# A change to a kernel

A Trainium2 kernel in Tile. Each change is traced through the code before it is run; then its result is given, and at the end why.

## The inputs

From the reference program:

~~~python
D_MODEL = 1024
BATCH = 1
SEQ = 512
DEPTH = 2
DEC_BATCH = 8
DEC_SEQ = 8
PAST_LEN = 4096
PAGE_SIZE = 128
N_META = 16
N_MIXERS = 2
N_LAYERS_A = (DEPTH + 1) // 2
N_LAYERS_B = DEPTH // 2
S5_WIDTH = D_MODEL
S5_GROUP = 16
S5_GROUPS = S5_WIDTH // S5_GROUP
S5_STATE = 64
RG_WIDTH = D_MODEL
RG_BLOCKS = 4
RG_BLOCK = RG_WIDTH // RG_BLOCKS
RG_CONV = 4
RG_C = 8.0
FF_WIDTH = 2816
FF_CONV = 3
DN_ALPHA = (2 * DEPTH) ** 0.25
DN_BETA = (8 * DEPTH) ** -0.25
LN_EPS = 1e-5
kernel_name = "s5_rglru_convffn_deepnorm_meta_step"
~~~

The reference program's inputs, by name, type and shape:

~~~text
x_prompt: float32 [1, 512, 1024]
x_sample: float32 [8, 8, 1024]
state_s5_re: float32 [1, 8, 64, 64]
state_s5_im: float32 [1, 8, 64, 64]
state_rg_h: float32 [1, 8, 1024]
state_rg_conv: float32 [1, 8, 3, 1024]
state_ffn_conv: float32 [2, 8, 2, 5632]
meta_tokens: float32 [16, 1024]
s5_w_in: float32 [1, 1024, 1024]
s5_lam_re: float32 [1, 64, 64]
s5_lam_im: float32 [1, 64, 64]
s5_log_step: float32 [1, 64]
s5_b_re: float32 [1, 64, 64, 16]
s5_b_im: float32 [1, 64, 64, 16]
s5_c_re: float32 [1, 64, 16, 64]
s5_c_im: float32 [1, 64, 16, 64]
s5_d: float32 [1, 1024]
s5_w_out: float32 [1, 1024, 2048]
rg_w_in: float32 [1, 1024, 2048]
rg_conv_w: float32 [1, 4, 1024]
rg_conv_b: float32 [1, 1024]
rg_w_gates: float32 [1, 4, 256, 512]
rg_b_gates: float32 [1, 2048]
rg_lam: float32 [1, 1024]
rg_w_out: float32 [1, 1024, 1024]
ffn_w_up: float32 [2, 1024, 5632]
ffn_conv_w: float32 [2, 3, 5632]
ffn_conv_b: float32 [2, 5632]
ffn_w_down: float32 [2, 2816, 1024]
ln_g: float32 [2, 2, 1024]
ln_b: float32 [2, 2, 1024]
~~~

## The kernel

This version passes the check below. Parts that the changes do not touch are left out, as marked.

~~~python
import math
from contextlib import ExitStack
import concourse.bass as bass
import concourse.tile as tile
from concourse import mybir
from concourse.masks import make_identity
F32 = mybir.dt.float32
F32R = mybir.dt.float32r
I32 = mybir.dt.int32
AF = mybir.ActivationFunctionType
ALU = mybir.AluOpType
P = 128
NT = 592
TP = 528
HALF = 296
C0 = 216
DM = 8
FT = 22
NP = 32
CH = 8
# ... lines 21 to 23 left out
EPS = 1e-5
MAGIC = 1.5 * 2.0 ** 23
GROUPS = ((0, 8), (8, 15), (15, 22))
AHEAD = (8, 15)
NQ = 4
# ... lines 29 to 36 stand in the diff
SM_COLS = dict(fcw=(0, 264), fcb=(264, 352), rcw=(352, 384), rcb=(384, 392), bg=(392, 408), lam=(408, 416),
               lng=(416, 448), lnb=(448, 480), h0=(480, 544), rhist=(544, 736))
SM_N = 736
def ffn_keys(l):
    keys = []
    up = lambda q: [("up", l, q), ("up", l, q + FT)]
    done = 0
    for g, (k0, k1) in enumerate(GROUPS):
# ... lines 45 to 56 left out
def trunk(tc, x, xn, s5p, s5bc, smp, fhist, w5i, w5o, wri, wrg, wro, wup, wdn, o_y, o_s5, o_rgh, o_rgc, o_ffc):
    nc = tc.nc
    V, G, A, T = nc.vector, nc.gpsimd, nc.scalar, nc.tensor
    with ExitStack() as ctx:
        cst = ctx.enter_context(tc.tile_pool(name="cst", bufs=1))
        wp = ctx.enter_context(tc.tile_pool(name="wp", bufs=1))
# ... lines 63 to 75 stand in the diff
                return w5i[key[1]], 8
            if kind == "s5out":
                return w5o[key[1]], 8
            if kind == "rgin":
                return wri[key[1]], 8
# ... lines 81 to 93 left out
        at = {"load": 0, "hi": 0, "conv": 0, "get": 0}
        def load(to):
            while at["load"] < min(to, len(keys)):
                src, kk = source(keys[at["load"]])
                t = wp.tile([P, 8, P], F32, tag="wraw", name="wraw", bufs=3)
                nc.sync.dma_start(t[:, 0:kk, :], src)
                raw[at["load"]] = (t, kk)
                at["load"] += 1
        def convert_hi(to):
            while at["hi"] < min(to, len(keys)):
                t, kk = raw[at["hi"]]
                hi = wp.tile([P, 8, P], F32R, tag="whi", name="whi", bufs=4)
                A.activation(hi[:, 0:kk, :], t[:, 0:kk, :], AF.Copy)
                ready[at["hi"]] = [hi, None]
                at["hi"] += 1
        def convert_lo(to, eng=V):
            while at["conv"] < min(to, len(keys)):
                t, kk = raw.pop(at["conv"])
                hi = ready[at["conv"]][0]
                lo = wp.tile([P, 8, P], F32R, tag="wlo", name="wlo", bufs=4)
                eng.tensor_tensor(lo[:, 0:kk, :], t[:, 0:kk, :], hi[:, 0:kk, :].bitcast(F32), op=ALU.subtract)
                ready[at["conv"]][1] = lo
                at["conv"] += 1
# ... lines 117 to 121 left out
        def weights(key, ahead=True, eng=V):
            i = at["get"]
            assert keys[i] == key, (keys[i], key)
            at["get"] += 1
            if ahead:
                pump(i + 5, i + 3, eng)
            return ready.pop(i)
        def mm3(out, w, k, xh, xl, start, stop):
            hi, lo = w
# ... lines 131 to 133 left out
        def part(ps, w, srcs, cols, k0=0, k1=None, first=True, last=True, wk=0):
            k1 = len(srcs) if k1 is None else k1
            into(ps[:, C0 + cols[0]:C0 + cols[1]], w, srcs, cols, k0, k1, first, last, wk)
        def into(out, w, srcs, cols, k0, k1, first, last, wk=0):
            c0, c1 = cols
# ... lines 139 to 141 left out
        def split(src, hi, lo, scols=slice(0, NT)):
# ... lines 143 to 148 left out
        sm = cst.tile([P, SM_N], F32, name="sm")
        smc = lambda n: sm[:, SM_COLS[n][0]:SM_COLS[n][1]]
# ... lines 151 to 153 left out
        rcb, bg, lam = smc("rcb"), smc("bg"), smc("lam")
        lng = smc("lng").rearrange("p (i m) -> p i m", m=DM)
        lnb = smc("lnb").rearrange("p (i m) -> p i m", m=DM)
        h0 = smc("h0").rearrange("p (m s) -> p m s", s=8)
# ... lines 158 to 186 stand in the diff
        def glu_part(m, h, k1, ahead=True):
            if m not in GW:
                GW[m] = (weights(("s5out", m), ahead), weights(("s5out", m + DM), ahead))
            ps, k0 = GL.pop((m, h), None) or (psum(), 0)
            c0, c1 = FULL[h]
            for i, w in enumerate(GW[m]):
                for k in range(k0, k1):
                    mm3(ps[:, 512 * i:512 * i + HALF], w, k, GY[k][0][:, c0:c1], GY[k][1][:, c0:c1], k == 0, k == DM - 1)
            GL[m, h] = ps, k1
# ... lines 196 to 202 stand in the diff
            bB = s5.tile([P, DM, 2, NQ * 16], F32, name="bB")
            col = lambda n: sp0[:, S5_COLS[n][0]:S5_COLS[n][1]]
            lre, lim, ls, dsk = col("lre"), col("lim"), col("ls"), col("dsk")
            sb = s5.tile([P, 2 * CH - 1, 16], F32, name="lagsb")
            G.memset(sb[:, 0:CH - 1, :], 0.0)
            diag = s5.tile([P, 16], F32, name="diag")
            G.tensor_copy(diag, ident[:, 0:16])
# ... lines 210 to 214 left out
            sel_a, sel_b = (s5.tile([P, NQ, 16, CH], F32, name=f"sel{n}") for n in range(2))
            for n in range(4):
                rows = slice(32 * n, 32 * n + 32)
                G.tensor_copy(sel_a[rows], ident[rows, rows].rearrange("p (i j) -> p i j", i=NQ)[:, :, None, :].to_broadcast(
                    [32, NQ, 16, CH]))
            for n in range(2):
                rows = slice(64 * n, 64 * n + 64)
                G.tensor_copy(sel_b[rows], ident[rows, rows].rearrange("p (i h) -> p i h", i=NQ)[:, :, :, None].to_broadcast(
                    [64, NQ, 16, CH]))
            apr, api, nai = (s5.tile([P, NP, CH + 1], F32, name=f"ap{n}") for n in range(3))
            G.memset(apr[:, :, 0:1], 1.0)
            G.memset(api[:, :, 0:1], 0.0)
# ... lines 227 to 338 stand in the diff
                t = wide()
                t1, t2 = (t[:, i, 0:64 * n].rearrange("p (q i h) -> p q i h", q=n, h=16) for i in range(2))
                qv = [v[:, NQ * a0:NQ * a1].rearrange("p (q i) -> p q i", i=NQ)[:, :, :, None].to_broadcast(shape)
                      for v in (qr, qi)]
                br, bi = (bB[:, a0:a1, a].rearrange("p q (i h) -> p q i h", h=16) for a in range(2))
                for (a, b, op), r in zip(((br, bi, ALU.subtract), (bi, br, ALU.add)), range(2)):
                    V.tensor_tensor(t1, a, qv[0], op=ALU.mult)
                    V.tensor_tensor(t2, b, qv[1], op=ALU.mult)
                    V.tensor_tensor(bb[:, a0:a1, r], t1, t2, op=op)
            sm8 = s5.tile([P, 2, NP, 8], F32, name="sm8")
            m8b = m8[:, :, None].to_broadcast([P, NP, 8])
            hold = s5.tile([P, NP, 2, 9], F32, name="hold")
            sxt = [s5.tile([P, 2, NQ, NK + 1], F32, name=f"sx{b}") for b in range(2)]
            for t in sxt:
                G.memset(t[:, :, :, 0:1], 0.0)
            U, XW, CC, BST, VV, BT, TOE = {}, {}, {}, {}, {}, {}, {}
# ... lines 355 to 377 stand in the diff
            def phases(a):
                n2 = 2 * NQ
                ph = s5.tile([P, NK, n2], I32, tag="ph", name="ph")
                V.tensor_copy(ph[:, 0, :], ph8[:, n2 * a:n2 * a + n2])
                n = 1
                while n < KP:
                    w = min(n, KP - n)
                    V.tensor_tensor(ph[:, n:n + w, :], ph[:, 0:w, :], ph[:, n - 1:n, :].to_broadcast([P, w, n2]),
                                    op=ALU.add)
                    n += w
                V.tensor_copy(ph[:, KP:NK, :], ph[:, 0:1, :].to_broadcast([P, NK - KP, n2]))
                pc = s5.tile([P, NK, n2], I32, tag="t", name="pc", bufs=4)
                V.tensor_tensor(pc.rearrange("p k q -> p (k q)"), ph.rearrange("p k q -> p (k q)"),
                                quarter.to_broadcast([P, NK * n2]), op=ALU.add)
                PH[a] = ph, pc
            def tables(a):
                for t, c in zip(PH.pop(a), (HALF, 0)):
                    for i in range(2):
                        A.activation(RES[2 * a + i][:, c:c + HALF].rearrange("p (q k) -> p q k", q=NQ),
                                     t[:, :, NQ * i:NQ * i + NQ].rearrange("p k i -> p i k"), AF.Sin,
                                     scale=2 * math.pi / 2.0 ** 32)
            def fetch_c(q):
                CC[q] = s5.tile([P, 256], F32, tag="bc", name="bc", bufs=2)
                nc.sync.dma_start(CC[q], s5bc[q, :, 128:384])
            def assemble(q):
                cc = CC[q].rearrange("p (a i g h) -> p a i g h", a=2, g=2, h=16)
                c = s5.tile([P, 2, NQ, 16], F32, tag="cq", name="cq", bufs=2)
                bst = bsts[q % 2]
                for g in range(2):
                    rows = slice(64 * g, 64 * g + 64)
                    A.activation(c[rows, 0], cc[rows, g, :, g, :], AF.Copy)
                    A.activation(c[rows, 1], cc[rows, 1 - g, :, g, :], AF.Copy, scale=-1.0)
                    for r in range(2):
# ... lines 411 to 417 stand in the diff
                A.activation(dst, pt[:, 0:n * P].rearrange("p (n s) -> p n s", n=n), AF.Copy)
            def turn_b(a0, a1):
# ... lines 420 to 445 stand in the diff
                sh = [P, NQ, CH, 16]
                for m, (a, b) in enumerate(((0, apr), (1, api), (0, nai), (1, apr))):
                    G.tensor_tensor(v[:, m], c[:, a, :, None, :].to_broadcast(sh),
# ... lines 449 to 455 stand in the diff
                for n in range(4):
                    for i in range(NQ):
                        T.matmul(pl[32 * i:32 * i + 32, 16:P], bst[:, n // 2, i, :],
                                 v[:, n, i, 0:CH - 1, :].rearrange("p d h -> p (d h)"), start=n == 0, stop=n == 3)
                BST[q] = pl
            def windows(q):
                pl = BST.pop(q)
                A.activation(sb[:, CH:2 * CH - 1, :].rearrange("p d h -> p (d h)"), pl[:, 16:P], AF.Copy)
# ... lines 464 to 466 left out
                src = bass.AP(tensor=sb.tensor, offset=sb.offset, ap=[sb.ap[0], [16, CH], [1, P]])
                nc.sync.dma_start(TOE[q].rearrange("g (h j) c -> (g h) j c", j=CH), src)
            def fetch_lags(q):
                lagged = s5.tile([P, NG, P], F32, tag="lagged", name="lagged", bufs=2)
                nc.sync.dma_start(lagged, TOE[q].rearrange("g p c -> p g c"))
                TOE[q] = lagged
            def decays(q):
                d0 = s5.tile([P, NQ, NK], F32, tag="d0", name="d0")
                A.activation(d0, m8[:, NQ * q:NQ * q + NQ, None].to_broadcast([P, NQ, NK]), AF.Copy)
                G.memset(d0[:, :, 0:1], 0.0)
                G.memset(d0[:, :, KP:NK], 0.0)
# ... lines 478 to 493 stand in the diff
                cs_ = RES[q].rearrange("p (a t) -> p a t", a=2)
                a, b = (v[:, None, :].to_broadcast(both) for v in ST.pop(q))
                m1, m2 = wide(), wide()
                V.tensor_tensor(m1, a, cs_, op=ALU.mult)
                V.tensor_tensor(m2, b, cs_, op=ALU.mult)
                V.tensor_tensor(m1[:, 0], m1[:, 0], m2[:, 1], op=ALU.add)
                V.tensor_tensor(m1[:, 1], m2[:, 0], m1[:, 1], op=ALU.subtract)
                v = m1.rearrange("p a (q k) -> p a q k", q=NQ)[:, :, :, KP:NK]
# ... lines 502 to 506 left out
            def turned(q):
# ... lines 508 to 513 left out
                quad = lambda t: t.rearrange("p (q k) -> p q k", q=NQ)
                V.tensor_tensor(sx[:, 0, :, 1:NK + 1], quad(m2[:, 0]), quad(m3[:, 1]), op=ALU.subtract)
                V.tensor_tensor(sx[:, 1, :, 1:NK + 1], quad(m2[:, 1]), quad(m3[:, 0]), op=ALU.add)
            def ends(q):
                sx, n = sxt[q % 2], slice(NQ * q, NQ * q + NQ)
                A.activation(hold[:, n].rearrange("p n r s -> p r n s"), sx[:, :, :, KP:NK + 1], AF.Copy)
                A.activation(sx[:, :, :, KP:NK], sp1[:, :, n, :], AF.Copy)
# ... lines 521 to 547 stand in the diff
            def residual(m0, m1):
                for m in range(m0, m1):
                    nc.sync.dma_start(RES[m], xn[m])
            def split_gy(q, eng=V):
                GY[q] = hlpair()
                gy = RES[q].rearrange("p (j k) -> p k j", j=CH)
# ... lines 554 to 666 stand in the diff
            return [(wk.tile([P, NT], F32R, tag="hb", name="hi", bufs=16),
                     wk.tile([P, NT], F32R, tag="hb", name="lo", bufs=16)) for _ in range(DM)]
        def stat(tag):
            return wk.tile([P, NT], F32, tag=tag, name=tag)
        class Norm:
            def __init__(self, i, scale=1.0):
                self.i, self.eps = i, scale * EPS
# ... lines 674 to 765 left out
        def skewed(ms, prod, evac, norm, cols, hl, nxt, n, cuts, plan, slots=None, out=None, tail=4):
# ... lines 767 to 837 left out
        def whole(slots, m, cols):
            ps = psum()
# ... lines 840 to 848 left out
        def glu_prod(m, h, k0, k1, ahead=True):
            if (m, h) == (1, 0):
                pump(16, 14)
            glu_part(m, h, k1, ahead)
        def glu_evac(m, h):
            ps = GL.pop((m, h))[0]
            cs_ = slice(HALF * h, HALF * h + HALF)
            t = tmp()
            A.activation(t[:, cs_], ps[:, 512:512 + HALF], AF.Tanh, scale=0.5)
# ... lines 858 to 865 stand in the diff
                        {"late": lambda: (A.activation(scr, scr, AF.Tanh), convert_hi(at["conv"] + 2)),
                         0: [lambda: convert_lo(at["hi"], G)], 1: [0], 3: [1],
                         5: [lambda: convert(at["conv"] + 1, G)]}, tail=2)
        def ffn(l, *args):
            with tc.tile_pool(name=f"ff{l}", bufs=1) as fp:
                return ffn_in(fp, l, *args)
        def ffn_in(fp, l, HL, u0, d0, i_norm, hl_out, opened, nxt, out):
# ... lines 873 to 878 left out
            th = fp.tile([P, 2 * FT, 8], F32, name="th")
# ... lines 880 to 886 left out
            def conv(m):
                ps, _ = ups.pop(m)
# ... lines 889 to 975 left out
        V.tensor_tensor(uu, al, lam, op=ALU.min)
        _, uu = expm1(wk, uu, [P, DM], "sp")
        A.activation(l1, uu, AF.Ln, bias=1.0)
        V.tensor_scalar(e1, l1, -1.0, None, op0=ALU.mult)
        ey, _ = expm1(wk, e1, [P, DM], "spn")
        sp2, sp4 = sc("sp2", DM), sc("sp4", DM)
        V.scalar_tensor_tensor(uu, ey, 1.0, uu, op0=ALU.add, op1=ALU.mult)
        V.tensor_tensor(uu, uu, ey, op=ALU.add)
        V.tensor_tensor(l1, l1, uu, op=ALU.add)
        V.tensor_scalar(al, al, 0.0, None, op0=ALU.max)
        V.tensor_tensor(l1, l1, al, op=ALU.add)
        V.tensor_scalar(sp2, l1, 2.0, None, op0=ALU.mult)
        V.tensor_scalar(sp4, l1, -4.0, None, op0=ALU.mult)
        bgh = sc("bgh", 2 * DM)
        V.tensor_scalar(bgh, bg, 0.5, None, op0=ALU.mult)
# ... lines 991 to 994 left out
        G.tensor_tensor(hc, rh, wb(0, 3), op=ALU.mult)
# ... lines 996 to 1002 left out
        rg = rgs.enter_context(tc.tile_pool(name="rg", bufs=1))
        YH, XC, GT = [], {}, {}
# ... lines 1005 to 1092 left out
        held, slots = {}, {}
        def ro_prod(m, h, k0, k1, ahead=True):
# ... lines 1095 to 1144 left out
    s5p = np.concatenate([
        state(a["s5_lam_re"][0]), state(a["s5_lam_im"][0]),
        state(np.repeat(a["s5_log_step"][0][:, None], 64, 1)), dsk,
        state(s0[0]), state(s0[1]), stacked(*s0).reshape(P, -1)], 1)
# ... lines 1149 to 1153 left out
    s5bc = np.concatenate([b, c], 2)
# ... lines 1155 to 1158 left out
    smp = np.concatenate([
        flat(chan(a["ffn_conv_w"]).transpose(0, 1, 3, 2)),
        flat(chan(a["ffn_conv_b"])),
        flat(chan(a["rg_conv_w"][0]).transpose(0, 2, 1)),
        flat(chan(a["rg_conv_b"][0])), flat(chan(a["rg_b_gates"][0])), flat(chan(a["rg_lam"][0])),
        flat(chan(a["ln_g"])), flat(chan(a["ln_b"])),
# ... lines 1165 to 1177 left out
    arrays, args = {}, []
# ... lines 1179 to 1183 left out
        args.append(nc.dram_tensor(n, s, F32, kind="ExternalOutput").ap())
# ... lines 1185 to 1188 left out
    s5 = r["o_s5"].reshape(2, 64, 2 * NP, 9).transpose(0, 3, 2, 1)
# ... lines 1190 to 1196 left out
~~~

## The check

Each version is built for the chip and then run in the instruction-level simulator with its race detector on. The run must end, and the outputs must be finite and agree with the reference within bounds. A version can fail by a data race, a semaphore race, a deadlock, NaN or inf, wrong values, a read of memory that it has not written, or a refusal by the build. The simulator fills memory that was never written with NaN and refuses most reads of bytes that still belong to an earlier tile. Tile gives a tile its slot at its first write; tiles of one tag take their slots in the order in which the code first writes them, while other ready work may be reordered; a deadlock over slots is found when the kernel is built. The race detector takes semaphore waits and drains, with what follows from them, as order. Queue order serves between TensorE's matmuls and transposes, except in the row-tile case below; on another engine it does not order a compute instruction's write after an earlier compute instruction's read, whatever the distance. It also counts as data races, when nothing orders them, two engines on one PSUM bank and 32-partition quadrant, reads included; two matmuls from different row tiles of one tiling mode into one bank and quadrant; and two Pool instructions in which different Q7 cores both read or both write the same 16 partitions, the cores being counted from each operand's start partition. A wait on an engine's compute instruction covers its earlier compute instructions. Most reads of SBUF or PSUM bytes last written under another tensor's name are refused, padding included.

## Change 1, to the kernel above

~~~diff
--- before.py
+++ after.py
@@ -29,8 +29,7 @@
 NG = 2 * NQ
 SHARED = (2, 5, 7)
 CENTER = 4
-PJ0 = 3
-YPROJ = (1,)
+PJ0 = 5
 S5_COLS = dict(lre=(0, 32), lim=(32, 64), ls=(64, 96), dsk=(96, 104), sre=(104, 360), sim=(360, 616),
                sst=(616, 1128))
 S5_N0, S5_N = 104, 1128
@@ -63,13 +62,13 @@
         hlp = ctx.enter_context(tc.tile_pool(name="hlp", bufs=1))
         rp = ctx.enter_context(tc.tile_pool(name="rp", bufs=1))
         RES = [rp.tile([P, NT], F32, name=f"res{m}") for m in range(DM)]
-        pp0 = ctx.enter_context(tc.tile_pool(name="pp0", bufs=1, space=bass.MemoryType.PSUM))
+        pp = ctx.enter_context(tc.tile_pool(name="pp", bufs=1, space=bass.MemoryType.PSUM))
         order = [0, 1, 2, 3]
         def psum(i=None):
             i = order[0] if i is None else i
             order.remove(i)
             order.append(i)
-            return (pp if i else pp0).tile([P, 1024], F32, tag=f"mm{i}", name="mm")
+            return pp.tile([P, 1024], F32, tag=f"mm{i}", name="mm")
         def source(key):
             kind = key[0]
             if kind == "s5in":
@@ -158,29 +157,48 @@
         def hlpair():
             return (hlp.tile([P, NT], F32R, tag="hl", name="hi", bufs=16),
                     hlp.tile([P, NT], F32R, tag="hl", name="lo", bufs=16))
-        def expm1(pool, src, shape, name, both=True):
+        def expm1_steps(pool, src, shape, name, both=True):
             def t(tag, dt=F32):
                 return pool.tile(shape, dt, tag=f"ex_{tag}_{shape[1]}", name=f"{name}_{tag}")
             c, n, r, q, i = t("c"), t("n"), t("r"), t("q"), t("i", I32)
             V.tensor_scalar(c, src, -87.0, 88.0, op0=ALU.max, op1=ALU.min)
+            yield
             V.tensor_scalar(n, c, 1.4426950408889634, MAGIC, op0=ALU.mult, op1=ALU.add)
+            yield
             V.tensor_scalar(n, n, MAGIC, None, op0=ALU.subtract)
+            yield
             V.scalar_tensor_tensor(r, n, -0.693359375, c, op0=ALU.mult, op1=ALU.add)
+            yield
             V.scalar_tensor_tensor(r, n, 2.12194440e-4, r, op0=ALU.mult, op1=ALU.add)
+            yield
             V.tensor_scalar(q, r, 1.0 / math.factorial(8), None, op0=ALU.mult)
+            yield
             for d in range(7, 0, -1):
                 V.scalar_tensor_tensor(q, q, 1.0 / math.factorial(d), r, op0=ALU.add, op1=ALU.mult)
+                yield
             V.tensor_scalar(i, n, 127.0, 8388608.0, op0=ALU.add, op1=ALU.mult)
+            yield
             s = i.bitcast(F32)
             ex = pool.tile(shape, F32, name=f"{name}_ex")
             V.scalar_tensor_tensor(ex, q, 1.0, s, op0=ALU.add, op1=ALU.mult)
+            yield
             if not both:
                 return None, ex
             V.tensor_tensor(q, q, s, op=ALU.mult)
+            yield
             V.tensor_scalar(c, s, 1.0, None, op0=ALU.subtract)
+            yield
             res = pool.tile(shape, F32, name=f"{name}_em1")
             V.tensor_tensor(res, q, c, op=ALU.add)
+            yield
             return res, ex
+        def expm1(*args):
+            g = expm1_steps(*args)
+            while True:
+                try:
+                    next(g)
+                except StopIteration as end:
+                    return end.value
         FULL = ((0, HALF), (HALF, NT))
         HX = [hlpair() for _ in range(DM)]
         GY, GL, GW = [None] * DM, {}, {}
@@ -196,7 +214,6 @@
         with ExitStack() as c5:
             dp = c5.enter_context(tc.tile_pool(name="dp", bufs=1, space=bass.MemoryType.DRAM))
             s5 = c5.enter_context(tc.tile_pool(name="s5", bufs=1))
-            sp = c5.enter_context(tc.tile_pool(name="sp", bufs=1, space=bass.MemoryType.PSUM))
             sp0 = s5.tile([P, S5_N0], F32, name="sp0")
             nc.sync.dma_start(sp0, s5p[:, 0:S5_N0])
             sp1 = s5.tile([P, 2, NP, 8], F32, name="sp1")
@@ -227,112 +244,108 @@
             def wide():
                 return s5.tile([P, 2, HALF], F32, tag="t", name="t", bufs=4)
             stage = [RES[k] if k < 4 else wide().rearrange("p a t -> p (a t)") for k in range(DM)]
-            for h in (0, 1):
-                for k in range(DM):
-                    c = slice(HALF * h, HALF * h + HALF)
-                    t = stage[k][:, c]
-                    nc.sync.dma_start(t, x[k, :, c])
-                    if k == 0:
-                        load(h + 1)
-                        convert_hi(h + 1)
-                        convert_lo(h + 1)
-                    A.activation(HX[k][0][:, c], t, AF.Copy)
-                    V.tensor_tensor(HX[k][1][:, c], t, HX[k][0][:, c].bitcast(F32), op=ALU.subtract)
-            nc.sync.dma_start(bB, s5bc[:, :, 0:128].rearrange("q p (a c) -> p q a c", a=2))
-            nc.sync.dma_start(sp1, s5p[:, S5_COLS["sre"][0]:S5_COLS["sim"][1]].rearrange(
-                "p (r n s) -> p r n s", r=2, s=8))
+            def split_x(k, h):
+                c = slice(HALF * h, HALF * h + HALF)
+                nc.sync.dma_start(stage[k][:, c], x[k, :, c])
+                A.activation(HX[k][0][:, c], stage[k][:, c], AF.Copy)
+                V.tensor_tensor(HX[k][1][:, c], stage[k][:, c], HX[k][0][:, c].bitcast(F32), op=ALU.subtract)
             S = [P, NP]
             cnt = [0]
             def small(shape=None, dt=F32):
                 cnt[0] += 1
                 if shape is not None:
-                    return s5.tile(shape, dt, name=f"sp{cnt[0]}")
+                    return s5.tile(shape, dt, name=f"pv{cnt[0]}")
                 n, slots = cnt[0], NT // NP
                 v = RES[DM - 1 - n // slots][:, NP * (n % slots):NP * (n % slots) + NP]
                 return v if dt == F32 else v.bitcast(dt)
-            def tt(a, b, op, out=None):
-                out = small() if out is None else out
-                V.tensor_tensor(out, a, b, op=op)
-                return out
-            _, step = expm1(s5, ls, S, "step", False)
-            rl = tt(lre, step, ALU.mult)
-            em1, mag = expm1(s5, rl, S, "mag")
-            th = tt(lim, step, ALU.mult)
-            nt_, r = small(), small()
-            V.tensor_scalar(nt_, th, 1.0 / (2 * math.pi), MAGIC, op0=ALU.mult, op1=ALU.add)
-            V.tensor_scalar(nt_, nt_, MAGIC, None, op0=ALU.subtract)
-            c1 = 6.28125
-            c2 = 1.9340515136718750e-3
-            c3 = 2 * math.pi - c1 - c2
-            V.scalar_tensor_tensor(r, nt_, -c1, th, op0=ALU.mult, op1=ALU.add)
-            V.scalar_tensor_tensor(r, nt_, -c2, r, op0=ALU.mult, op1=ALU.add)
-            V.scalar_tensor_tensor(r, nt_, -c3, r, op0=ALU.mult, op1=ALU.add)
-            ph1, ph2, ph4, ph8 = small(None, I32), small(None, I32), small(None, I32), small(S, I32)
-            V.tensor_scalar(ph1, r, 2.0 ** 31 / math.pi, 2147483520.0, op0=ALU.mult, op1=ALU.min)
-            V.tensor_tensor(ph2, ph1, ph1, op=ALU.add)
-            V.tensor_tensor(ph4, ph2, ph2, op=ALU.add)
-            V.tensor_tensor(ph8, ph4, ph4, op=ALU.add)
-            hh, z = small(), small()
-            V.tensor_scalar(hh, r, 0.5, None, op0=ALU.mult)
-            tt(hh, hh, ALU.mult, z)
-            sn, cs = small(), small()
-            V.tensor_scalar(sn, z, 1.0 / math.factorial(13), None, op0=ALU.mult)
-            for d in (11, 9, 7, 5, 3):
-                V.scalar_tensor_tensor(sn, sn, (-1.0) ** ((d - 1) // 2) / math.factorial(d), z, op0=ALU.add, op1=ALU.mult)
-            V.scalar_tensor_tensor(sn, sn, 1.0, hh, op0=ALU.add, op1=ALU.mult)
-            V.tensor_scalar(cs, z, 1.0 / math.factorial(12), None, op0=ALU.mult)
-            for d in (10, 8, 6, 4, 2):
-                V.scalar_tensor_tensor(cs, cs, (-1.0) ** (d // 2) / math.factorial(d), z, op0=ALU.add, op1=ALU.mult)
-            V.tensor_scalar(cs, cs, 1.0, None, op0=ALU.add)
-            omc, sth, cth = small(), small(), small()
-            V.scalar_tensor_tensor(omc, sn, 2.0, sn, op0=ALU.mult, op1=ALU.mult)
-            V.scalar_tensor_tensor(sth, sn, 2.0, cs, op0=ALU.mult, op1=ALU.mult)
-            V.tensor_scalar(cth, omc, -1.0, 1.0, op0=ALU.mult, op1=ALU.add)
-            nr, ni = tt(em1, cth, ALU.mult), tt(mag, sth, ALU.mult)
-            tt(nr, omc, ALU.subtract, nr)
-            den = tt(lre, lre, ALU.mult)
-            t0 = tt(lim, lim, ALU.mult)
-            tt(den, t0, ALU.add, den)
-            V.reciprocal(den, den)
-            V.tensor_scalar(apr[:, :, 1], nr, 1.0, None, op0=ALU.add)
-            V.tensor_copy(api[:, :, 1], ni)
-            qr, qi = small(S), small(S)
-            tt(nr, lre, ALU.mult, qr)
-            tt(ni, lim, ALU.mult, t0)
-            tt(qr, t0, ALU.add, qr)
-            tt(qr, den, ALU.mult, qr)
-            tt(ni, lre, ALU.mult, qi)
-            tt(nr, lim, ALU.mult, t0)
-            tt(qi, t0, ALU.subtract, qi)
-            tt(qi, den, ALU.mult, qi)
-            tc_ = small([P, NP, CH // 2])
-            def cmul(a, n, o0):
-                shape = [P, NP, n]
-                ar, ai = (v[:, :, a:a + 1].to_broadcast(shape) for v in (apr, api))
-                xr, xi = (v[:, :, 1:1 + n] for v in (apr, api))
-                outr, outi = (v[:, :, o0:o0 + n] for v in (apr, api))
-                t = tc_[:, :, 0:n]
-                tt(ai, xi, ALU.mult, t)
-                tt(ar, xr, ALU.mult, outr)
-                tt(outr, t, ALU.subtract, outr)
-                tt(ai, xr, ALU.mult, t)
-                tt(ar, xi, ALU.mult, outi)
-                tt(outi, t, ALU.add, outi)
-            cmul(1, 1, 2)
-            cmul(2, 2, 3)
-            cmul(4, 4, 5)
-            V.tensor_scalar(nai, api, -1.0, None, op0=ALU.mult)
-            m8 = tt(mag, mag, ALU.mult, small(S))
-            tt(m8, m8, ALU.mult, m8)
-            tt(m8, m8, ALU.mult, m8)
+            ph8, qr, qi, m8 = small(S, I32), small(S), small(S), small(S)
             quarter = small([P, 1], I32)
             V.memset(quarter, 1 << 30)
+            tc_ = small([P, NP, CH // 2])
+            def tt(a, b, op, out):
+                V.tensor_tensor(out, a, b, op=op)
+            def parameters():
+                _, step = yield from expm1_steps(s5, ls, S, "step", False)
+                rl, th = small(), small()
+                yield tt(lre, step, ALU.mult, rl)
+                yield tt(lim, step, ALU.mult, th)
+                nt_, r = small(), small()
+                yield V.tensor_scalar(nt_, th, 1.0 / (2 * math.pi), MAGIC, op0=ALU.mult, op1=ALU.add)
+                yield V.tensor_scalar(nt_, nt_, MAGIC, None, op0=ALU.subtract)
+                c1 = 6.28125
+                c2 = 1.9340515136718750e-3
+                c3 = 2 * math.pi - c1 - c2
+                yield V.scalar_tensor_tensor(r, nt_, -c1, th, op0=ALU.mult, op1=ALU.add)
+                yield V.scalar_tensor_tensor(r, nt_, -c2, r, op0=ALU.mult, op1=ALU.add)
+                yield V.scalar_tensor_tensor(r, nt_, -c3, r, op0=ALU.mult, op1=ALU.add)
+                hh, z = small(), small()
+                yield V.tensor_scalar(hh, r, 0.5, None, op0=ALU.mult)
+                yield tt(hh, hh, ALU.mult, z)
+                sn, cs = small(), small()
+                yield V.tensor_scalar(sn, z, 1.0 / math.factorial(13), None, op0=ALU.mult)
+                for d in (11, 9, 7, 5, 3):
+                    yield V.scalar_tensor_tensor(sn, sn, (-1.0) ** ((d - 1) // 2) / math.factorial(d), z,
+                                                 op0=ALU.add, op1=ALU.mult)
+                yield V.scalar_tensor_tensor(sn, sn, 1.0, hh, op0=ALU.add, op1=ALU.mult)
+                yield V.tensor_scalar(cs, z, 1.0 / math.factorial(12), None, op0=ALU.mult)
+                for d in (10, 8, 6, 4, 2):
+                    yield V.scalar_tensor_tensor(cs, cs, (-1.0) ** (d // 2) / math.factorial(d), z,
+                                                 op0=ALU.add, op1=ALU.mult)
+                yield V.tensor_scalar(cs, cs, 1.0, None, op0=ALU.add)
+                omc, sth, cth = small(), small(), small()
+                yield V.scalar_tensor_tensor(omc, sn, 2.0, sn, op0=ALU.mult, op1=ALU.mult)
+                yield V.scalar_tensor_tensor(sth, sn, 2.0, cs, op0=ALU.mult, op1=ALU.mult)
+                yield V.tensor_scalar(cth, omc, -1.0, 1.0, op0=ALU.mult, op1=ALU.add)
+                em1, mag = yield from expm1_steps(s5, rl, S, "mag")
+                nr, ni = small(), small()
+                yield tt(em1, cth, ALU.mult, nr)
+                yield tt(mag, sth, ALU.mult, ni)
+                yield tt(nr, omc, ALU.subtract, nr)
+                yield V.tensor_scalar(apr[:, :, 1], nr, 1.0, None, op0=ALU.add)
+                yield V.tensor_copy(api[:, :, 1], ni)
+                def cmul(a, n, o0):
+                    shape = [P, NP, n]
+                    ar, ai = (v[:, :, a:a + 1].to_broadcast(shape) for v in (apr, api))
+                    xr, xi = (v[:, :, 1:1 + n] for v in (apr, api))
+                    outr, outi = (v[:, :, o0:o0 + n] for v in (apr, api))
+                    t = tc_[:, :, 0:n]
+                    yield tt(ai, xi, ALU.mult, t)
+                    yield tt(ar, xr, ALU.mult, outr)
+                    yield tt(outr, t, ALU.subtract, outr)
+                    yield tt(ai, xr, ALU.mult, t)
+                    yield tt(ar, xi, ALU.mult, outi)
+                    yield tt(outi, t, ALU.add, outi)
+                yield from cmul(1, 1, 2)
+                yield from cmul(2, 2, 3)
+                yield from cmul(4, 4, 5)
+                for r_, t in enumerate((apr, api)):
+                    A.activation(apw[:, :, r_], t[:, :, 0:CH].rearrange("p (q i) j -> p q i j", i=NQ), AF.Copy)
+                ph1, ph2, ph4 = small(None, I32), small(None, I32), small(None, I32)
+                yield V.tensor_scalar(ph1, r, 2.0 ** 31 / math.pi, 2147483520.0, op0=ALU.mult, op1=ALU.min)
+                yield V.tensor_tensor(ph2, ph1, ph1, op=ALU.add)
+                yield V.tensor_tensor(ph4, ph2, ph2, op=ALU.add)
+                yield V.tensor_tensor(ph8, ph4, ph4, op=ALU.add)
+                den, t0 = small(), small()
+                yield tt(lre, lre, ALU.mult, den)
+                yield tt(lim, lim, ALU.mult, t0)
+                yield tt(den, t0, ALU.add, den)
+                yield V.reciprocal(den, den)
+                yield tt(nr, lre, ALU.mult, qr)
+                yield tt(ni, lim, ALU.mult, t0)
+                yield tt(qr, t0, ALU.add, qr)
+                yield tt(qr, den, ALU.mult, qr)
+                yield tt(ni, lre, ALU.mult, qi)
+                yield tt(nr, lim, ALU.mult, t0)
+                yield tt(qi, t0, ALU.subtract, qi)
+                yield tt(qi, den, ALU.mult, qi)
+                yield V.tensor_scalar(nai, api, -1.0, None, op0=ALU.mult)
+                yield tt(mag, mag, ALU.mult, m8)
+                yield tt(m8, m8, ALU.mult, m8)
+                yield tt(m8, m8, ALU.mult, m8)
             bb = s5.tile([P, DM, 2, NQ, 16], F32, name="bb")
             bT = bB.rearrange("p q a c -> p q (a c)")
             aT = s5.tile([P, DM // 2, P], F32, name="aT")
             apw = RES[4][:, 0:512].rearrange("p (q r i j) -> p q r i j", q=DM, r=2, i=NQ)
-            for r, t in enumerate((apr, api)):
-                A.activation(apw[:, :, r], t[:, :, 0:CH].rearrange("p (q i) j -> p q i j", i=NQ), AF.Copy)
             def bbar(a0, a1):
                 n = a1 - a0
                 shape = [P, n, NQ, 16]
@@ -355,23 +368,21 @@
             UT, UD, GD, PJ, PH, D0, ST = {}, {}, {}, {}, {}, {}, {}
             def by_group(dram):
                 return dram.rearrange("c t -> (c t)").rearrange("(g p k) -> p g k", g=NG, k=NK)
-            def project(m, h, ahead=False):
+            def project(m, h):
                 if h == 0:
-                    UT[m] = (weights(("s5in", m), ahead), s5.tile([P, NT], F32, tag="ut", name="ut", bufs=2))
-                    if m in YPROJ:
-                        PJ[m] = [sp.tile([P, 512], F32, tag="y", name="y", bufs=2) for _ in range(2)]
-                    else:
-                        t = pp0.tile([P, 1024], F32, tag="mm0", name="mm")
-                        PJ[m] = [t[:, 0:512], t[:, 512:1024]]
+                    UT[m] = (weights(("s5in", m), False), s5.tile([P, NT], F32, tag="ut", name="ut", bufs=2))
                 w, ut = UT[m]
                 c0, c1 = FULL[h]
-                ps = PJ[m][h][:, 0:HALF]
+                ps = psum(3 if m < PJ0 and h else 0)[:, 0:HALF]
                 for k in range(DM):
                     mm3(ps, w, k, HX[k][0][:, c0:c1], HX[k][1][:, c0:c1], k == 0, k == DM - 1)
-                A.activation(ut[:, c0:c1], ps, AF.Copy)
+                PJ[m, h] = ps
+            def projected(m, h):
+                c0, c1 = FULL[h]
+                A.activation(UT[m][1][:, c0:c1], PJ.pop((m, h)), AF.Copy)
                 if h == 1:
                     UD[m] = dp.tile([P, NT], F32, name=f"ud{m}")
-                    nc.scalar.dma_start(UD[m], ut)
+                    nc.scalar.dma_start(UD[m], UT[m][1])
             def fetch_u(q):
                 U[q] = s5.tile([P, NG, NK], F32, tag="u", name="u", bufs=3)
                 nc.sync.dma_start(U[q], by_group(UD.pop(q)))
@@ -411,7 +422,7 @@
                         A.activation(bst[rows, r, :, 16 * g:16 * g + 16], bb[rows, q, r], AF.Copy)
                 CC[q] = c
             def turn(dst, srcs):
-                pt = sp.tile([P, 512], F32, tag="tr", name="tr", bufs=2)
+                pt = psum(2)
                 for n, s_ in enumerate(srcs):
                     T.transpose(pt[:, n * P:(n + 1) * P], s_, ident)
                 n = len(srcs)
@@ -420,26 +431,26 @@
                 turn(bT[:, a0:a1], [bb[:, q].rearrange("p r i h -> p (r i h)") for q in range(a0, a1)])
             def flip_b(q):
                 BT[q] = s5.tile([P, 3, NQ * P], F32, tag="bt", name="bt")
-                pt = [sp.tile([P, 512], F32, tag="tr", name="tr", bufs=2) for _ in range(2)]
+                pt = psum(0).rearrange("p (r c) -> p r c", r=2)
                 for i in range(NQ):
                     for r in range(2):
                         rows = slice(64 * r, 64 * r + 64)
-                        T.matmul(pt[r][:, i * P:(i + 1) * P], sel_b[rows, i].rearrange("p h j -> p (h j)"),
+                        T.matmul(pt[:, r, i * P:(i + 1) * P], sel_b[rows, i].rearrange("p h j -> p (h j)"),
                                  bT[rows, q, :], start=True, stop=True)
-                A.activation(BT[q][:, 0], pt[0], AF.Copy)
-                A.activation(BT[q][:, 1], pt[1], AF.Copy)
-                A.activation(BT[q][:, 2], pt[1], AF.Copy, scale=-1.0)
-            def operators(q):
-                b3 = BT.pop(q)
-                XW[q] = s5.tile([P, 2, 2, NQ * P], F32, tag="xw", name="xw")
-                pt = [sp.tile([P, 512], F32, tag="tr", name="tr", bufs=2) for _ in range(2)]
+                A.activation(BT[q][:, 0:2], pt, AF.Copy)
+                A.activation(BT[q][:, 2], pt[:, 1], AF.Copy, scale=-1.0)
+            def spread(q):
+                XW[q] = pt = psum(2).rearrange("p (r c) -> p r c", r=2)
                 for i in range(NQ):
                     for r in range(2):
                         rows = slice(32 * (q % 2 * 2 + r), 32 * (q % 2 * 2 + r) + 32)
-                        T.matmul(pt[r][:, i * P:(i + 1) * P], sel_a[rows, i].rearrange("p h j -> p (h j)"),
+                        T.matmul(pt[:, r, i * P:(i + 1) * P], sel_a[rows, i].rearrange("p h j -> p (h j)"),
                                  aT[rows, q // 2, :], start=True, stop=True)
+            def operators(q):
+                b3, pt = BT.pop(q), XW[q]
+                XW[q] = s5.tile([P, 2, 2, NQ * P], F32, tag="xw", name="xw")
                 for r, part in enumerate((b3[:, 0:2], b3[:, 0:3:2])):
-                    V.tensor_tensor(XW[q][:, r], part, pt[r][:, None, :].to_broadcast([P, 2, NQ * P]), op=ALU.mult)
+                    V.tensor_tensor(XW[q][:, r], part, pt[:, r:r + 1, :].to_broadcast([P, 2, NQ * P]), op=ALU.mult)
             def carries(q):
                 c = CC[q]
                 VV[q] = v = s5.tile([P, 4, NQ, CH, 16], F32, tag="v", name="v", bufs=2)
@@ -449,7 +460,7 @@
                                     b[:, NQ * q:NQ * q + NQ, 1:CH + 1, None].to_broadcast(sh), op=ALU.mult)
             def lags(q):
                 v, c, bst = VV[q], CC.pop(q), bsts[q % 2]
-                pl = sp.tile([P, 512], F32, tag="tr", name="tr", bufs=2)
+                pl = psum(2)
                 for n in range(2):
                     for i in range(NQ):
                         T.matmul(pl[32 * i:32 * i + 32, 0:16], bst[:, n, i, :], c[:, n, i, :], start=n == 0, stop=n == 1)
@@ -478,16 +489,16 @@
                 D0[q] = d0
             def states(q):
                 u, x_ = U[q], XW.pop(q)
-                pb = []
-                for n, terms in (("br", (x_[:, 0, 0], x_[:, 1, 1])), ("bi", (x_[:, 1, 0], x_[:, 0, 1]))):
-                    ps = sp.tile([P, 512], F32, tag=n, name=n, bufs=1)
+                pb, pt = [], psum(1)
+                for n, terms in enumerate(((x_[:, 0, 0], x_[:, 1, 1]), (x_[:, 1, 0], x_[:, 0, 1]))):
+                    ps = pt[:, 512 * n:512 * n + HALF]
                     for i in range(NQ):
                         for t, w in enumerate(terms):
                             for g in range(2):
                                 T.matmul(ps[64 * g:64 * g + 64, NK * i:NK * i + NK],
                                          w[:, P * i + 64 * g:P * i + 64 * g + 64], u[:, 2 * i + g, :],
                                          start=t == 0, stop=t == 1)
-                    pb.append(ps[:, 0:HALF])
+                    pb.append(ps)
                 ST[q] = pb
             both = [P, 2, HALF]
             def scans(q):
@@ -521,27 +532,28 @@
             def outputs(q):
                 v, toe, u, sx = VV.pop(q), TOE.pop(q), U.pop(q), sxt[q % 2]
                 gu = s5.tile([P, NG, NK], F32, tag="gu", name="gu", bufs=2)
-                ps = [sp.tile([P, 512], F32, tag="y", name="y", bufs=2) for _ in range(2)]
+                pt = psum(3)
+                ps = [pt[:, 512 * g:512 * g + HALF] for g in range(2)]
                 at_ = lambda g, i: ps[g][:, NK * i:NK * i + NK]
-                for g in range(2):
-                    for i in range(NQ):
-                        T.matmul(at_(g, i), toe[:, 2 * i + g, :], u[:, 2 * i + g, :], start=i == 0, stop=False,
-                                 skip_group_check=True)
                 for i in range(NQ):
                     for m in range(4):
                         for g in range(2):
                             rows = slice(64 * g, 64 * g + 64)
                             T.matmul(at_(g, i), v[rows, m, i].rearrange("p d h -> p (d h)"), sx[rows, m // 2, i, 0:NK],
-                                     start=False, stop=m == 3, skip_group_check=True)
+                                     start=i + m == 0, stop=False, skip_group_check=True)
+                for i in range(NQ):
+                    for g in range(2):
+                        T.matmul(at_(g, i), toe[:, 2 * i + g, :], u[:, 2 * i + g, :], start=False, stop=True,
+                                 skip_group_check=True)
                 gv = gu.rearrange("p (i g) k -> p i g k", g=2)
                 for g in range(2):
-                    A.activation(gv[:, :, g, :], ps[g][:, 0:HALF].rearrange("p (i k) -> p i k", i=NQ), AF.Gelu_apprx_tanh)
+                    A.activation(gv[:, :, g, :], ps[g].rearrange("p (i k) -> p i k", i=NQ), AF.Gelu_apprx_tanh)
                 GD[q] = dp.tile([P, NT], F32, name=f"gd{q}")
                 nc.scalar.dma_start(by_group(GD[q]), gu)
             def fetch_gy(q):
                 gd = by_group(GD.pop(q)).rearrange("(j h) g k -> g h j k", j=CH)
                 for g in range(NG):
-                    nc.sync.dma_start(RES[q][16 * g:16 * g + 16, :].rearrange("p (j k) -> p j k", j=CH), gd[g])
+                    (nc.sync, nc.scalar)[g % 2].dma_start(RES[q][16 * g:16 * g + 16, :].rearrange("p (j k) -> p j k", j=CH), gd[g])
             def run(f, q, *a):
                 if 0 <= q < DM:
                     f(q, *a)
@@ -554,113 +566,167 @@
                 hi, lo = (t.rearrange("p (k j) -> p k j", j=CH) for t in GY[q])
                 A.activation(hi, gy, AF.Copy)
                 eng.tensor_tensor(lo, gy, hi.bitcast(F32), op=ALU.subtract)
-            fetch_c(0)
-            fetch_c(1)
-            phases(0)
-            bbar(0, 2)
-            for m in range(PJ0):
-                for h in (0, 1):
-                    project(m, h, True)
-            nc.sync.dma_start(sm, smp)
+            ahead = parameters()
+            def some(n):
+                for _ in range(n):
+                    next(ahead, None)
+            def convert_next():
+                convert_hi(at["conv"] + 1)
+                convert_lo(at["conv"] + 1)
             proj = [(m, h) for m in range(PJ0, DM) for h in (0, 1)]
             def project_next():
                 if proj:
-                    project(*proj.pop(0))
-            def more_weights():
-                if at["get"] < DM:
-                    load(min(at["get"] + 4, DM + 4))
-                    convert_hi(at["get"] + 2)
-                    convert_lo(at["hi"])
+                    project(*proj[0])
+            def projected_next():
+                if proj:
+                    projected(*proj.pop(0))
             with tc.manual_schedule():
+                some(24)
+                for k in range(DM):
+                    split_x(k, 0)
+                    if k == 0:
+                        load(1)
+                        convert_next()
+                    some(2)
+                    if k == 3:
+                        load(2)
+                project(0, 0)
+                convert_next()
+                for k in range(DM):
+                    split_x(k, 1)
+                    some(3)
+                nc.sync.dma_start(bB, s5bc[:, :, 0:128].rearrange("q p (a c) -> p q a c", a=2))
+                nc.sync.dma_start(sp1, s5p[:, S5_COLS["sre"][0]:S5_COLS["sim"][1]].rearrange(
+                    "p (r n s) -> p r n s", r=2, s=8))
+                load(3)
+                fetch_c(0)
+                fetch_c(1)
+                load(4)
+                projected(0, 0)
+                project(0, 1)
+                convert_next()
+                projected(0, 1)
+                load(5)
+                project(1, 0)
+                projected(1, 0)
+                some(40)
+                project(1, 1)
+                convert_next()
+                projected(1, 1)
+                some(200)
+                bbar(0, 2)
+                project(2, 0)
                 turn(aT, [apw[:, 2 * n:2 * n + 2].rearrange("p q r i j -> p (q r i j)") for n in range(DM // 2)])
+                projected(2, 0)
                 turn_b(0, 2)
+                convert_next()
+                load(6)
+                project(2, 1)
+                projected(2, 1)
+                phases(0)
                 flip_b(0)
+                spread(0)
+                operators(0)
+                project(3, 0)
+                projected(3, 0)
+                fetch_u(0)
+                fetch_u(1)
                 tables(0)
-                operators(0)
-                fetch_u(0)
                 assemble(0)
+                G.tensor_tensor(sm8[:, 0], sp1[:, 0], m8b, op=ALU.mult)
+                G.tensor_tensor(sm8[:, 1], sp1[:, 1], m8b, op=ALU.mult)
                 carries(0)
+                decays(0)
+                project(3, 1)
+                projected(3, 1)
+                nc.sync.dma_start(sm, smp)
+                fetch_c(2)
+                convert_next()
+                bbar(2, 5)
                 flip_b(1)
                 assemble(1)
-                decays(0)
-                G.tensor_tensor(sm8[:, 0], sp1[:, 0], m8b, op=ALU.mult)
-                G.tensor_tensor(sm8[:, 1], sp1[:, 1], m8b, op=ALU.mult)
-                phases(1)
-                tables(1)
-                bbar(2, 5)
                 turn_b(2, 5)
+                project(4, 0)
+                projected(4, 0)
+                project(4, 1)
+                projected(4, 1)
                 for s in range(DM):
                     last = s == DM - 1
-                    run(fetch_gy, s - 2)
-                    run(fetch_u, s + 1)
+                    if s:
+                        run(fetch_u, s + 1)
+                        run(fetch_c, s + 2)
+                    load(min(at["conv"] + 3, 12))
                     states(s)
                     scans(s)
                     if last:
                         lags(s)
                         windows(s)
-                        fetch_lags(s)
                     else:
+                        project_next()
+                        spread(s + 1)
                         operators(s + 1)
-                        project_next()
+                        projected_next()
                     run(ends, s - 1)
                     run(outputs, s - 1)
+                    run(fetch_gy, s - 2)
                     turned(s)
-                    run(carries, s + 1)
                     if not last:
+                        run(carries, s + 1)
                         lags(s)
                         windows(s)
-                        fetch_lags(s)
-                        decays(s + 1)
-                    run(fetch_c, s + 2)
-                    run(assemble, s + 2)
-                    run(flip_b, s + 2)
-                    project_next()
-                    more_weights()
+                    fetch_lags(s)
+                    if at["conv"] < 12:
+                        convert_next()
                     if s == 0:
+                        phases(1)
+                        tables(1)
                         phases(2)
                         tables(2)
                         bbar(5, 8)
-                        turn_b(5, 8)
                         phases(3)
                         tables(3)
-                    if s == 4:
-                        load(10)
-                    if s == 5:
-                        split_gy(0)
-                        convert_hi(10)
-                        convert_lo(10)
-                        split_gy(1)
-                        load(12)
-                        glu_part(0, 0, 2, False)
+                        turn_b(5, 8)
+                    run(flip_b, s + 2)
+                    run(assemble, s + 2)
+                    run(decays, s + 1)
+                    project_next()
+                    projected_next()
+                    run(split_gy, s - 3)
                     if s == 6:
-                        split_gy(2)
-                        split_gy(3)
+                        GL[0, 0] = psum(0), 0
                         glu_part(0, 0, 4, False)
-                        convert_hi(12)
-                    if last:
-                        convert_lo(12)
-                        split_gy(4)
-                        residual(0, 2)
                 a, b = DM - 2, DM - 1
+                if at["conv"] < 12:
+                    convert_next()
+                glu_part(0, 0, 5, False)
+                GL[0, 1] = psum(1), 0
+                glu_part(0, 1, 5, False)
+                ends(b)
+                split_gy(a - 1)
                 fetch_gy(a)
-                ends(b)
+                residual(0, 4)
                 outputs(b)
                 load(15)
-                split_gy(5)
-                residual(2, 4)
+                GL[1, 0] = psum(2), 0
+                glu_part(1, 0, 6, False)
                 glu_part(0, 0, 6, False)
+                glu_part(0, 1, 6, False)
+                fetch_gy(b)
                 split_gy(a)
-                fetch_gy(b)
+                GL[1, 1] = psum(3), 0
+                glu_part(1, 1, 6, False)
+                for m in range(2):
+                    for h in range(2):
+                        glu_part(m, h, b, False)
                 st = s5.tile([P, NP, 2, 9], F32, tag="gu", name="st", bufs=2)
                 for r in range(2):
                     for g in range(2):
                         A.activation(st[64 * r:64 * r + 64, :, g, :], hold[64 * g:64 * g + 64, :, r, :], AF.Copy)
                 nc.sync.dma_start(o_s5, st.rearrange("p n g s -> p (n g) s"))
-                residual(4, 6)
+                residual(4, 7)
                 split_gy(b)
-                residual(6, 8)
+                residual(7, 8)
         wk = ctx.enter_context(tc.tile_pool(name="wk", bufs=1))
-        pp = ctx.enter_context(tc.tile_pool(name="pp", bufs=1, space=bass.MemoryType.PSUM))
         def tmp():
             return wk.tile([P, NT], F32, tag="tmp", name="tmp", bufs=11)
         def hltiles():
@@ -858,8 +924,6 @@
             V.scalar_tensor_tensor(t[:, cs_], t[:, cs_], 1.0, ps[:, 0:HALF], op0=ALU.add, op1=ALU.mult)
             V.scalar_tensor_tensor(RES[m][:, cs_], RES[m][:, cs_], 2.0 * ALPHA, t[:, cs_], op0=ALU.mult, op1=ALU.add)
             norm.add(m, FULL[h])
-        glu_part(0, 1, 6, False)
-        glu_part(1, 0, 6, False)
         HL1 = hltiles()
         up_first = lambda l: [("up", l, m) for m in (0, FT, 1)]
         opened = skewed(list(range(DM)), glu_prod, glu_evac, norm, FULL, HL1, up_first(0), DM, (4, 4),
~~~

### Trace

1. Hunks in order.
   - Constants: `PJ0` 3→5, `YPROJ` removed.
   - `psum` takes all four tags `mm0..mm3` from one pool `pp`, opened early; `pp0` and `sp` go.
   - `expm1` becomes a generator plus a wrapper.
   - The x split becomes `split_x`, and the S5 parameter code becomes the generator `parameters`.
   - `project` is divided into `project`/`projected`.
   - `turn`, `flip_b`, `lags`, `states` and `outputs` use `psum(0..3)`; `spread` is separated from `operators`.
   - `outputs` runs its `v` matmuls before its `toe` matmuls.
   - `fetch_gy` alternates the sync and scalar queues.
   - The manual schedule is rewritten.
   - `glu_part` runs further ahead, to k=7 on four tiles.

2. PSUM space. Four tags of `[P, 1024]` F32 are 4 × 4096 = 16384 bytes, exactly the 16 KiB per partition that the Trainium skill's PSUM page gives. `sp` is gone and `pp` is not opened twice. Each tile covers two whole banks, split at column 512. Closed.

3. Generators. Does every value still come out of `expm1`? The wrapper catches `StopIteration` and returns `end.value`, which is `(res, ex)`. `yield from` gives `step`, then `em1, mag`. The `ex_*_32` tags have one slot each; "step" ends before "mag" begins, so the slots free in code order. Every `tt` call shown now passes `out`.

4. `small()` addresses. Shaped tiles take counts 1 to 6 (`ph8, qr, qi, m8, quarter, tc_`). Views run from `rl`=7 to `t0`=24. With 592//32 = 18 slots, 7..17 lie in `RES[7]` at columns 224..576 and 18..24 in `RES[6]` at columns 0..224. `stage` uses `RES[0..3]` and `apw` uses `RES[4]`, so nothing collides. `tables(3)` overwrites `RES[6]`, `RES[7]` at s=0, after the generator is exhausted. `r` keeps its own view until `ph1`. The names `pv1..pv6` do not meet `sp0`/`sp1`.

5. First reads of parameters. `bbar(0, 2)`, `turn(aT, ...)`, `phases(0)`, `sm8` and `decays(0)` all follow `some(200)`. The steps number well under the 304 requested by then, so `qr`, `qi`, `apw`, `ph8` and `m8` are written. `project(0, 0)` reads only columns 0:296 of `HX`, written by `split_x(k, 0)`; `project(0, 1)` follows `split_x(k, 1)`. No unwritten read.

6. Weight slots (`wraw` 3, `whi`/`wlo` 4). `load(1)`, convert key 0; `load(2)` at k=3; key 1 converts after `project(0,0)`; `load(3)`, then `load(4)` takes raw 0's slot, already read. Key 2 converts after `project(0,1)`, key 3 after `project(1,1)`. Key 4 converts after `project(2,0)` in key 0's slot, last read by `project(0,1)`. Key 5 follows `project(3,1)`. Loop: s=0 loads to 9 and converts 6 after `project(5,0)`; s=1 converts 7; s=2 converts 8, after `project(7,0)` has popped 7. At s=5 key 11 takes key 7's slot, free after `project(7,1)` at s=2. The pops at s=6 are keys 8 and 9, both complete. `load(15)` replaces raws 9..11, all converted. No wait points forward.

7. Tag `mm0` under one slot. Could a new first write precede the old tile's last read? Each `project` to it is followed by `projected` before any other `psum(0)`. At s=0: `project(5,0)`, `projected`, `project(5,1)` after the earlier `flip_b(1)`, `projected`... The code order corrects one detail: `run(flip_b, s + 2)` comes before the second `project_next`. `flip_b(2)` reads its tile within itself, so `project(5,1)` still waits only on earlier reads. The last `flip_b(7)` is at s=5; `GL[0, 0]` takes the slot at s=6 and no later `psum(0)` is in the schedule.

8. Tags `mm1`, `mm2`, `mm3`. `states(s)` is read by `scans(s)` at once; `GL[0,1]` comes after s=7. On `mm2`, `spread(s+1)` is read by `operators(s+1)` before `lags(s)`, and `windows(s)` reads that before `turn_b(5,8)` at s=0 or the next `spread`. `GL[1,0]` comes after `windows(7)`. On `mm3`, `project(m,1)` for m<5 ends before `outputs(0)` at s=1; `outputs(7)` ends with its Gelu reads before `GL[1,1]`. No cycle.

9. Row tiles. `flip_b` sends rows 0:64 to `pt[:, 0]` and rows 64:128 to `pt[:, 1]`, different banks. `spread` gives r=0 and r=1 different 32-row strips and different banks. Each next user of the slot waits for the ACT or VectorE reader, which waited for the matmuls. `operators` has one PSUM input and one SBUF input, which the PSUM page allows.

10. `outputs` accumulation. For each g, `start=i + m == 0` fires once in bank g, with 128 output partitions, clearing the whole bank. The first matmul at i=1..3 finds clear bits and overwrites its 74 columns; m=1..3 add; `toe` then adds with `start=False`. Only row tile g writes bank g in the 64-row mode, and the 128-row `toe` is another tiling mode with only one row tile. Sums are the same set of terms, reordered.

11. `states` puts `br` and `bi` at columns 0 and 512, separate banks. On the partitions it writes, each later `start` in a bank comes after the preceding column group is complete: i outermost, t then g, and g=0 and g=1 write different quadrants. Clearing bits leaves finished data intact.

12. Other rings. `u` (3): `fetch_u(s+1)` needs u(s−2), read by `outputs(s-2)` at s−1. `v` (2): `carries(s+1)` follows `outputs(s-1)`. `bc`: `fetch_c(2)` follows `assemble(0)`; `cq`: `assemble(s+2)` follows `lags(s)`. `xw`: `operators(s+1)` follows `states(s)`. `lagged`: needs `outputs(s-2)`. `t` (4): the four `stage` tiles are done before `bbar(0,2)`. `hl` (16): `split_gy(0)` at s=3 follows `project(7,1)` at s=2. `d0`: `decays(s+1)` follows `scans(s)`.

13. `GY` data. `fetch_gy(q)` at s=q+2 follows `outputs(q)` at s=q+1, and `split_gy(q)` at s=q+3. At s=6 `GY[0..3]` exist for `glu_part(0,0,4)`; then 4, 5, 6 are each split before k1 reaches 5, 6, 7. `residual(0,4)`, `(4,7)` and `(7,8)` come after the matching splits. The scalar-queue DMA is an ordinary copy; its dependencies on `gd` and `RES[q]` are tile accesses that Tile orders.

14. Hand-over. `GL` holds four tiles at k=7, `order` is [0,1,2,3], and load/conv/get stand at 15/12/12. Could `skewed` call `glu_prod` with k1 below 7, so that `GL[m, h] = ps, k1` steps back and k=6 is added twice? The body of `skewed` is left out, `tail=2` included; no printed line shows such a call.

15. Forecast: the traced slots, banks and first reads close. The riskiest new access is `outputs` writing `toe` onto the reordered accumulation, closed by `start=i + m == 0` once per bank. The unseen `skewed` leaves some risk of wrong values.

Verdict before the run: it passes the check (chance of passing: 80 in 100).

### Result

The version passed the check. It also gave the right result on a Trainium2 chip.

## Why change 1 passed

A near version deadlocked:

~~~text
DeadlockException: Deadlock detected!
Tile sp1_143 (needed by I-418, InstCustomDveAnt from kernel.py::327) is waiting for a slot of tag 'sp1' (without tag= or offset=, a tile's tag is its name) of pool 's5' (bufs=1); all of that tag's slots are held by sp1_109.
Tile bc_665 (needed by I-666, InstDMACopy from kernel.py::412) is waiting for a slot of tag 'bc' (without tag= or offset=, a tile's tag is its name) of pool 's5' (bufs=2); all of that tag's slots are held by bc_327, bc_329.
If the tiles on a line above must be live at the same time, raise bufs= for their tag or give some of them another tag.
  line 1249, in kernel: with tile.TileContext(nc) as tc:
~~~

From that version to this one:

~~~diff
--- before.py
+++ after.py
@@ -255,5 +255,5 @@
                 cnt[0] += 1
                 if shape is not None:
-                    return s5.tile(shape, dt, name=f"sp{cnt[0]}")
+                    return s5.tile(shape, dt, name=f"pv{cnt[0]}")
                 n, slots = cnt[0], NT // NP
                 v = RES[DM - 1 - n // slots][:, NP * (n % slots):NP * (n % slots) + NP]
~~~

The easiest place to break is the naming in `small`. A tile without `tag=` or `offset=` takes its name as tag, as the message says and the Tile rules have it. `s5` has `bufs=1` and already holds `sp1`, the state tile. The change moves `ph8, qr, qi, m8` to the front, so `ph8` is the first `small` call, with `cnt[0]` equal to 1.

The near version's `sp{cnt[0]}` names it `sp1`; this version's `pv{cnt[0]}` makes it `pv1`. That is the whole difference.

In the near version the state DMA takes the slot first (`sp1_109`). `sp1_143`, likely `ph8`, then waits for the state tile's last read in `ends`. `ends` follows `turned` and `scans`, which need `phases` and `tables`, and those read `ph8`: a cycle. The `bc` line is likely a consequence: `bc_327, bc_329` are `fetch_c(0)` and `fetch_c(1)`, and the third fetch waits for `assemble(0)`, itself stalled behind.

The kernel before the change used the same prefix safely. There `rl`, `th`, `nt_`, `r`, `ph1`, `ph2` and `ph4` took counts 1 to 7 as views of `RES`, so `ph8` became `sp8`.

The near version deadlocked at build, so it yields no program.

The trace in hindsight. Step 4 decided it: it counted the shaped tiles as 1 to 6 and set `pv1..pv6` against `sp0`/`sp1`, which is the collision the near version met. It did not spell out the cycle that a collision would cause. Recounted: views 7 to 24, 304 requested steps, weight keys 8 to 11 popped by the end of the schedule, and the four `GL` tiles at k=7 all hold.

Step 14 rested on the left-out body of `skewed`, as it said; the pass settles that doubt for the simulator, and the chip run also gave the right result. The reordered accumulation named as riskiest in step 15 held too.

To carry over. When a change reorders calls that build tile names from a counter, recount each generated name against every fixed name in the same pool, since the name of a tile without `tag=` or `offset=` is its tag and with `bufs=1` two long-lived tiles then share one slot.
